# A change to a kernel

A Trainium2 kernel in Tile for eight cores. Each change is traced through the code before it is run; then its result is given, and at the end why.

## The inputs

From the reference program:

~~~python
D_MODEL = 2048
BATCH = 1
SEQ = 256
DEPTH = 2
CHUNK = 64
EPS = 1e-6
N_EVEN = (DEPTH + 1) // 2
N_ODD = DEPTH // 2
GMLP_BLOCK = 128
A_HEADS = 8
A_HEAD_DIM = D_MODEL // 2 // A_HEADS
D_A = A_HEADS * A_HEAD_DIM
POOL_WINDOWS = (2, 4, 8, 16)
B_GROUPS = len(POOL_WINDOWS)
B_GROUP_DIM = D_MODEL // 2 // B_GROUPS
D_B = B_GROUPS * B_GROUP_DIM
C_HEADS = 16
Q_LORA = 512
KV_LORA = 512
NOPE_DIM = 128
ROPE_DIM = 64
V_DIM = 128
ROPE_THETA = 10000.0
Q_BLOCK = 128
D_FF = -(-8 * D_MODEL // (3 * 256)) * 256
kernel_name = "hybrid_gmlp_pool_mla_stream_trunk"
_drawn_inputs = setup_float32
def setup_float32(seed: int = 0) -> dict:
    key = jax.random.key(0)
    ks = jax.random.split(key, 24)
    f32 = jnp.float32
    def w(k, shape, fan_in):
        return jax.random.normal(k, shape, f32) * (fan_in ** -0.5)
    def gain(k, shape):
        return 1.0 + 0.05 * jax.random.normal(k, shape, f32)
    return {
        'x': jax.random.normal(ks[0], (BATCH, SEQ, D_MODEL), f32),
        'g_mix': gain(ks[1], (DEPTH, D_MODEL)),
        'g_ffn': gain(ks[2], (DEPTH, D_MODEL)),
        'g_final': gain(ks[3], (D_MODEL,)),
        'w_in_ab': w(ks[4], (N_EVEN, D_MODEL, 2 * D_A + D_B), D_MODEL),
        'g_v': gain(ks[5], (N_EVEN, D_A)),
        'w_s': w(ks[6], (N_EVEN, A_HEADS, GMLP_BLOCK, GMLP_BLOCK), GMLP_BLOCK),
        'b_s': 1.0 + 0.1 * jax.random.normal(ks[7], (N_EVEN, A_HEADS, GMLP_BLOCK), f32),
        'w_pool': w(ks[8], (N_EVEN, B_GROUPS, B_GROUP_DIM, B_GROUP_DIM), B_GROUP_DIM),
        'pool_scale': 1.0 + 0.1 * jax.random.normal(ks[9], (N_EVEN, D_B), f32),
        'w_out_ab': w(ks[10], (N_EVEN, D_A + D_B, D_MODEL), D_A + D_B),
        'w_in_c': w(ks[11], (N_ODD, D_MODEL, Q_LORA + KV_LORA + ROPE_DIM), D_MODEL),
        'g_cq': gain(ks[12], (N_ODD, Q_LORA)),
        'g_ckv': gain(ks[13], (N_ODD, KV_LORA)),
        'w_uq': w(ks[14], (N_ODD, Q_LORA, C_HEADS * (NOPE_DIM + ROPE_DIM)), Q_LORA),
        'w_ukv': w(ks[15], (N_ODD, KV_LORA, C_HEADS * (NOPE_DIM + V_DIM)), KV_LORA),
        'w_out_c': w(ks[16], (N_ODD, C_HEADS * V_DIM, D_MODEL), C_HEADS * V_DIM),
        'w_gate': w(ks[17], (DEPTH, D_MODEL, D_FF), D_MODEL),
        'w_up': w(ks[18], (DEPTH, D_MODEL, D_FF), D_MODEL),
        'w_down': w(ks[19], (DEPTH, D_FF, D_MODEL), D_FF),
    }
def setup_float32(seed=0):
    import zlib
    import numpy as np
    out = dict(_drawn_inputs(seed))
    spreads = {}
    factors = {'g_v': 3.106, 'g_cq': 8.0, 'g_ckv': 6.845}
    for name, (base, spread) in spreads.items():
        noise = np.random.default_rng([zlib.crc32(name.encode()), seed]).standard_normal(out[name].shape)
        drawn = base * np.exp(spread * noise) if base else spread * noise
        out[name] = __import__('jax').numpy.asarray(drawn.astype(out[name].dtype))
    for name, factor in factors.items():
        out[name] = (out[name] * factor).astype(out[name].dtype)
    return out
def setup_inputs():
    return {k: jnp.asarray(v).astype(jnp.bfloat16) for k, v in setup_float32(0).items()}
~~~

## The kernel

This version passes the check below. Parts that the changes do not touch are left out, as marked.

~~~python
import numpy as np
from contextlib import ExitStack
from concourse import mybir
import concourse.bass as bass
from concourse.libnrt import PhysicalAddress, get_dma_mask_from_physical, logical_to_physical_core_id
BF = mybir.dt.bfloat16
HF = mybir.dt.float16
F32 = mybir.dt.float32
ALU = mybir.AluOpType
ACTF = mybir.ActivationFunctionType
AX = mybir.AxisListType
BACKLOG = 2.6
NSEM = 37
A8 = ("core_a", "core_b", "hbm")
GROUPS = [list(range(8))]
EPS = 1e-6
WINDOWS = (2, 4, 8, 16)
def input_shard_spec():
    return {
        "g_ffn": (None, A8),
        "g_final": (A8,),
        "g_v": (None, A8),
# ... lines 23 to 34 left out
def band_table():
    t = np.arange(256)
    out = np.zeros((4, 128, 384), np.float16)
    for g, win in enumerate(WINDOWS):
        b = np.zeros((256, 256), np.float32)
        for tt in t:
            cnt = min(tt + 1, win)
            b[max(0, tt - win + 1):tt + 1, tt] = 1.0 / cnt
            b[tt, tt] -= 1.0
        out[g, :, 0:256] = b[0:128, :]
        out[g, :, 256:384] = b[128:256, 128:256]
    return out
def rope_table():
    pos = np.arange(256, dtype=np.float32)
    inv = (10000.0 ** (-np.arange(0, 64, 2, dtype=np.float32) / 64)).astype(np.float32)
    ang = inv[:, None] * pos[None, :]
    c, s = np.cos(ang), np.sin(ang)
    cos = np.concatenate([c, c, c, c], 0)
    sin = np.concatenate([-s, s, -s, s], 0)
    key = np.stack([np.concatenate([c, c], 0).T.reshape(2, 128, 64), np.concatenate([-s, s], 0).T.reshape(2, 128, 64)], 2)
    key = key.transpose(1, 0, 2, 3).reshape(128, 256)
    return np.concatenate([cos, sin, key], 1).astype(np.float32)
def kernel(tc, ins, outs):
    nc = tc.nc
    out = outs[0]
    ET = mybir.EngineType
    es = ExitStack()
    with es:
        W = es.enter_context(tc.sbuf_pool(name="w", bufs=1))
        C = es.enter_context(tc.sbuf_pool(name="c", bufs=1))
        T = es.enter_context(tc.sbuf_pool(name="t", bufs=2))
        P = es.enter_context(tc.psum_pool(name="p", bufs=1))
# ... lines 67 to 70 left out
        def gup(nm, dt=F32):
            return P.tile([128, 512 if dt == F32 else 1024], dt, name=nm, tag="gu", bufs=6)
        def sm(nm, dt=F32):
            return P.tile([128, 512 if dt == F32 else 1024], dt, name=nm, tag="sm", bufs=2)
        SYNC = mybir.DependencyInfo(mybir.DependencyClass.Sync, mybir.DependencyReason.DATA)
        queue = []
        def ld(o, i, cost, limit=BACKLOG, after=None):
            d = nc.sync.dma_start(out=o, in_=i)
            if after is not None:
                tc.add_manual_dep(d.ins, after.ins.name, SYNC)
            queue.append((d, cost))
            total = 0.0
            for prev, c in reversed(queue):
                total += c
                if total > limit:
                    if prev is not d:
                        tc.add_manual_dep(d.ins, prev.ins.name, SYNC)
                    break
            return d
        w8 = W.tile([128, 16, 256], BF, name="xinw", tag="w_oc")
        xtw = W.tile([128, 2, 16, 128], HF, name="xtw", tag="wd0")
        xt = [xtw[:, b] for b in range(2)]
        xin = w8[:].rearrange("p k n -> p (k n)").rearrange("p (b f) -> p b f", b=2)
        eye = C.tile([128, 128], F32, name="eye")
        eyeb = C.tile([128, 128], BF, name="eyeb")
        gm = C.tile([16, 128], BF, name="gm")
        gr = C.tile([16, 128], BF, name="gr")
        gf = C.tile([128, 32], F32, name="gf")
# ... lines 99 to 104 left out
        s1 = W.tile([128, 24 * 512], BF, name="s1", tag="s1")
# ... lines 106 to 108 left out
        for kk in range(0, 16, 8):
            ld(w_in[:, kk:kk + 8, 256:384], winab[:, kk:kk + 8, bass.ds(1024 + pid * 128, 128)], 1.46, 99)
        ws_in = C.tile([128, 128], BF, name="ws_in")
        band = C.tile([128, 384], HF, name="band")
        wp = C.tile([128, 2, 128], BF, name="wp")
        bsb = C.tile([128, 128], BF, name="bsb")
        xown = C.tile([128, 2, 256], BF, name="xown")
        small = [
            lambda: nc.sync.dma_start(out=ws_in[:], in_=ins["w_s"][0, 0]),
            lambda: nc.sync.dma_start(out=band[:], in_=band_d[bass.ds((pid // 2) * 128, 128), :]),
            lambda: nc.sync.dma_start(out=wp[:], in_=ins["w_pool"][0, 0].rearrange("(k p) n -> p k n", p=128)),
            lambda: nc.sync.dma_start(out=gr[0:2, :], in_=ins["g_mix"][1, bass.ds(pid * 256, 256)].rearrange("(j p) -> j p", p=128)),
        ]
        for kk in range(0, 16, 8):
            ld(w_in[:, kk:kk + 8, 0:256], winab[:, kk:kk + 8, bass.ds(2048 + (pid // 2) * 256, 256)], 1.57, 5.0)
            small[kk // 4]()
            small[kk // 4 + 1]()
        ld(w_in[:, 0:8, 384:512], winab[:, 0:8, bass.ds(pid * 128, 128)], 1.46, 5.0)
        nc.sync.dma_start(out=bsb[:], in_=ins["b_s"][0, 0:1, :].to_broadcast([128, 128]))
        ld(w_in[:, 8:16, 384:512], winab[:, 8:16, bass.ds(pid * 128, 128)], 1.46, 5.0)
        ld(xown[:], ins["x"][0, :, bass.ds(pid * 256, 256)].rearrange("(b p) f -> p b f", p=128), 0.3)
        oab4 = ins["w_out_ab"][0].rearrange("(k p) n -> p k n", p=128)
        for kk in (8, 12, 0, 4):
            ld(w_oab[:, kk:kk + 4, :], oab4[:, kk:kk + 4, :], 0.8, 5.0)
        def load_gu(layer, after=None):
            wg = W.tile([128, 16, 704], BF, name=f"wg{layer}", tag="wg")
            wu = W.tile([128, 16, 704], BF, name=f"wu{layer}", tag="wu")
            g4 = ins["w_gate"][layer].rearrange("(k p) n -> p k n", p=128)
            u4 = ins["w_up"][layer].rearrange("(k p) n -> p k n", p=128)
            for kt in range(16):
                limit = 2.2 if kt < 7 else BACKLOG
                ld(wg[:, kt, :], g4[:, kt, :], 0.55, limit, after=after if layer == 1 and kt == 5 else None)
                ld(wu[:, kt, :], u4[:, kt, :], 0.55, limit)
            return wg, wu
        def load_wd(layer, wd):
            src = ins["w_down"][layer].rearrange("(r f) n -> r f n", r=8)
            def tail():
                for r in range(8):
                    ld(wd[16 * r:16 * r + 16, 0:4, :], src[r, 640:704, :].rearrange("(p q) n -> p q n", q=4), 0.1)
            tail()
            for i in range(5):
                for h in range(2):
                    ld(wd[:, 4 + 8 * i + 4 * h:8 + 8 * i + 4 * h, :], src[4 * h:4 * h + 4, 128 * i:128 * i + 128, :].rearrange("r p n -> p r n"), 0.8)
        zero = C.tile([128, 256], BF, name="zero")
        nc.vector.memset(zero[:], 0.0)
        wcount = [0]
        def warm(n):
            wcount[0] += 1
            pw = sm(f"warm{wcount[0]}")
            for i in range(n):
                nc.tensor.matmul(pw[:, 0:256], zero[:, 0:128], zero[:], start=i == 0, stop=i == n - 1, skip_group_check=True)
        warm(16)
        nc.scalar.preload_act_table(ACTF.Gelu_apprx_tanh)
        nc.vector.tensor_copy(eyeb[:], eye[:])
        pgr = sm("pgr", BF)
        nc.tensor.transpose(pgr[:, 0:16], gm[:], eyeb[0:16, 0:16])
        nc.vector.tensor_copy(gf[:, 0:16], pgr[:, 0:16])
        stats = []
        for i in range(2):
            st = C.tile([128, 2, 128], F32, name=f"stat{i}")
            nc.gpsimd.memset(st[:], 0.0)
            stats.append(st)
        stats = [stats[i % 2] for i in range(5)]
        qr = C.tile([128, 256], HF, name="qr")
        xa = [C.tile([128, 16, 128], HF, name=f"xa{b}") for b in range(2)]
        xb = [C.tile([128, 16, 128], HF, name=f"xb{b}", tag=f"xb{b}") for b in range(2)]
        act = [[C.tile([128, 8, 2, 128], HF, name=f"act{b}{i}") for i in range(2)] for b in range(2)]
        act4 = C.tile([128, 8, 256], HF, name="act4")
        at = C.tile([128, 4, 256], HF, name="at_tail")
# ... lines 178 to 181 left out
        vst = C.tile([128, 8, 2], F32, name="vst")
        fst = [C.tile([128, 8, 1], F32, name=f"fst{b}") for b in range(2)]
        BK = lambda b: slice(b * 128, b * 128 + 128)
        cur = {}
        def open_cc(n, shared):
            cm = tc.collective(replica_groups=GROUPS, shared_outs=shared, sems=n)
            cur["cm"] = cm
            cur["cc"] = cm.__enter__()
            cur["i"] = 0
        def close_cc():
            cur["cm"].__exit__(None, None, None)
        open_cc(NSEM, [t[:] for t in (*xa, *xb, at, *act[0], *act[1], act4, vst, *fst, stats[0], stats[1])])
        nc.gpsimd.dma_start(out=gr[2:6, :], in_=ins["g_ffn"][:, :].rearrange("l (j p) -> (l j) p", p=128))
        nc.gpsimd.dma_start(out=gr[6:7, :], in_=ins["g_v"][:, :])
        nc.gpsimd.dma_start(out=gr[7:8, :], in_=ins["pool_scale"][:, :])
        nc.gpsimd.dma_start(out=gr[8:12, :], in_=ins["g_cq"][0].rearrange("(k p) -> k p", p=128))
        nc.gpsimd.dma_start(out=gr[12:16, :], in_=ins["g_ckv"][0].rearrange("(k p) -> k p", p=128))
        epst = C.tile([128, 1], F32, name="epst")
        nc.gpsimd.memset(epst[:], EPS)
        onesf = C.tile([128, 128], F32, name="onesf")
        nc.gpsimd.memset(onesf[:], 1.0)
        onesb = C.tile([128, 128], BF, name="onesb")
        nc.gpsimd.memset(onesb[:], 1.0)
        onesD = C.tile([128, 1], F32, name="onesD")
        nc.gpsimd.memset(onesD[:], 1.0 / 2048)
        SM2 = 192.0
        indc = C.tile([128, 2], F32, name="indc")
        nc.gpsimd.memset(indc[:], 0.0)
        nc.gpsimd.memset(indc[0:8, 1:2], 1.0 / 512)
        nc.gpsimd.memset(indc[0:4, 1:2], 0.0)
        nc.gpsimd.memset(indc[0:4, 0:1], SM2 / 512)
        indk = C.tile([128, 128], F32, name="indk")
        nc.gpsimd.memset(indk[:], 0.0)
        nc.gpsimd.memset(indk[0:8, :], 1.0 / 512)
        nc.gpsimd.memset(indk[0:4, :], 0.0)
        indx = C.tile([128, 130], F32, name="indx")
        nc.gpsimd.memset(indx[:], EPS / 2048)
        nc.gpsimd.memset(indx[:, 0:1], EPS * SM2 / 2048)
        eps2 = C.tile([128, 1], F32, name="eps2")
        nc.gpsimd.memset(eps2[:], EPS * EPS)
        epsq = C.tile([128, 2], F32, name="epsq")
        nc.gpsimd.memset(epsq[:], 0.0)
        nc.gpsimd.memset(epsq[:, 0:1], EPS * EPS * (SM2 - 1) / 128)
        negt = C.tile([128, 64], BF, name="negt")
        nc.gpsimd.memset(negt[:], 0.0)
        nc.gpsimd.memset(negt[0:1, :], -1.0e30)
        indm = C.tile([128, 128], BF, name="indm")
        nc.gpsimd.memset(indm[:], 0.0)
        nc.gpsimd.memset(indm[0:1, 0:64], 1.0)
        def ag(dst, src, pat="R p f -> S p R f", **kw):
            cc = cur["cc"]
            s = cc.sems[cur["i"]]
            cur["i"] += 1
            n = cc.remote_dma_broadcast_einops(dst, src, remote_sem=s, repeat=pat, **kw)
            cc.wait_inc(s, n, acquire=[dst])
        STAT = "R p f -> S (R p) f"
        def send_points(pairs):
# ... lines 239 to 241 left out
            for arm in tc.SwitchCoreId([ET.Pool], n=128):
# ... lines 243 to 249 left out
                inc = 8 * bin(engines).count("1")
                for sem, (dst, src) in zip(sems, pairs):
                    dsts = [bass.Dst(dst[:, rank, :], rid=pa.rid, pnc=pa.pnc, write_sem=sem.sem) for pa in peers]
                    cc.remote_dma_fused([bass.RemoteDMATransfer(dma_engine_mask=engines, srcs=[bass.Src(src)], dsts=dsts)])
            def wait():
                for sem, (dst, src) in zip(sems, pairs):
                    cc.wait_inc(sem, inc, acquire=[dst])
            return wait
        def mm(o, l, r, st, sp):
            nc.tensor.matmul(o, l, r, start=st, stop=sp, skip_group_check=True)
        newton = [0]
        def rsqrt_dve(o, ms, n, scale=1.0):
            newton[0] += 1
            xx = C.tile([128, n], F32, name=f"nwx{newton[0]}", tag=f"nwx{n}", bufs=2)
            ii = C.tile([128, n], mybir.dt.int32, name=f"nwi{newton[0]}", tag=f"nwi{n}", bufs=2)
            yy = C.tile([128, n], F32, name=f"nwy{newton[0]}", tag=f"nwy{n}", bufs=2)
            nc.vector.tensor_scalar(xx[:], ms, scale, EPS, ALU.mult, ALU.add)
            nc.vector.tensor_single_scalar(ii[:], xx[:].bitcast(mybir.dt.int32), 1, op=ALU.logical_shift_right)
            nc.vector.tensor_scalar(o.bitcast(mybir.dt.int32), ii[:], -1.0, float(0x5f1ffff9), ALU.mult, ALU.add)
            for c0, c1 in ((0.703952253, 0.703952253 * 2.38924456), (0.5, 1.5)):
                nc.vector.tensor_mul(yy[:], o, o)
                nc.vector.scalar_tensor_tensor(yy[:], yy[:], -c0, xx[:], ALU.mult, ALU.mult)
                nc.vector.scalar_tensor_tensor(o, yy[:], c1, o, ALU.add, ALU.mult)
        def rsqrt_ln(o, ms, bias=None):
            nc.scalar.activation(o, ms, ACTF.Ln, bias=epst[:, 0:1] if bias is None else bias)
            nc.scalar.activation(o, o, ACTF.Exp, scale=-0.5)
        def send_stat(sqs, stat, b, nm):
            ps = sm("ss_" + nm)
            for j, s in enumerate(sqs):
                mm(ps[:, 0:128], onesb[:], s, j == 0, j == len(sqs) - 1)
            row = T.tile([1, 128], F32, name="row_" + nm, tag="row")
            nc.vector.tensor_copy(row[:], ps[0:1, 0:128])
            ag(stat[0:8, b, :], row[:], STAT)
        def diag_row(cols, nm):
            n = len(cols)
            pr = sm("row_" + nm)
            for b, col in enumerate(cols):
                dg = T.tile([128, 128], F32, name=f"dg_{nm}{b}", tag="dg", bufs=2)
                nc.vector.tensor_scalar_mul(dg[:], eye[:], col)
                mm(pr[:, BK(b)], onesf[:], dg[:], b == 0, b == n - 1)
            rs = C.tile([128, n * 128], F32, name="rsr_" + nm, tag=f"rsr{n}", bufs=4 // n)
            nc.scalar.copy(rs[:], pr[:, 0:n * 128])
            return rs
        def stat_col(stat, b, nm):
            ps = sm("col_" + nm)
            mm(ps[:, 0:1], stat[:, b, :], onesD[:], True, True)
            rc = C.tile([128, 1], F32, name="rc_" + nm)
            return ps, rc
        xss = C.tile([128, 2], F32, name="xss")
        sqx = W.tile([128, 2048], BF, name="sqx", tag="wmix")
        for b in range(2):
            if b == 0:
                nc.scalar.activation(sqx[:], xin[:, b, :], ACTF.Square, accum_out=xss[:, b:b + 1])
            for q in range(2):
                ptx = gup(f"ptx{b}{q}", BF)
                for k in range(8):
                    kt = 8 * q + k
                    nc.tensor.transpose(ptx[:, BK(k)], xin[:, b, kt * 128:kt * 128 + 128], eyeb[:])
                if b == 1 and q == 1:
                    for k in range(4, 8):
                        nc.scalar.activation(xt[b][:, 8 + k, :], ptx[:, BK(k)], ACTF.Copy, scale=gf[:, 8 + k:9 + k])
                for k in range(0, 4 if b == 1 and q == 1 else 8, 4):
                    kt = 8 * q + k
                    nc.vector.tensor_mul(xt[b][:, kt:kt + 4, :], ptx[:, k * 128:k * 128 + 512].rearrange("p (k t) -> p k t", k=4), gf[:, kt:kt + 4].unsqueeze(2).to_broadcast([128, 4, 128]))
        nc.scalar.activation(sqx[:], xin[:, 1, :], ACTF.Square, accum_out=xss[:, 1:2])
        rsc = C.tile([128, 2], F32, name="rsc")
        rsqrt_dve(rsc[:], xss[:], 2, 1.0 / 2048)
        pv_ = gup("pvv")
        for b in range(2):
            for kt in range(16):
                mm(pv_[:, BK(b)], xt[b][:, kt, :], w_in[:, kt, 256:384], b == 0 and kt == 0, kt == 15)
        vt = C.tile([128, 2, 128], F32, name="vt", tag="sB")
        vh_ = C.tile([128, 2, 128], HF, name="vh_")
        vss = C.tile([128, 2], F32, name="vss")
        vsq = C.tile([128, 2, 128], F32, name="vsq", tag="sE")
# ... lines 325 to 330 left out
        wst = C.tile([128, 128], BF, name="wst")
# ... lines 332 to 334 left out
        zt = C.tile([128, 2, 256], HF, name="zt", tag="sG")
# ... lines 336 to 341 left out
        vs2 = C.tile([128, 2], F32, name="vs2")
        rsv = C.tile([128, 2], F32, name="rsv")
# ... lines 344 to 349 left out
        def umm(k0):
            for b in range(2):
                for kt in range(k0, k0 + 8):
                    mm(pu[:, BK(b)], w_in[:, kt, 384:512], xt[b][:, kt, :], b == 0 and kt == 0, kt == 15)
        umm(0)
        pd = [gup(f"pd{c}") for c in range(2)]
        dt_ = C.tile([128, 2, 256], HF, name="dt", tag="sH")
# ... lines 357 to 362 left out
        py = gup("py")
# ... lines 364 to 367 left out
        yt = T.tile([128, 256], HF, name="yt", tag="ob")
# ... lines 369 to 371 left out
        u1 = C.tile([128, 256], F32, name="u1", tag="sC")
        ut = C.tile([128, 256], F32, name="ut", tag="sD")
# ... lines 374 to 379 left out
        mg = C.tile([128, 2, 128], F32, name="mg", tag="sE")
        atile = T.tile([128, 256], HF, name="atile", tag="ob")
# ... lines 382 to 385 left out
        res = C.tile([128, 2, 256], F32, name="res0", tag="res", bufs=2)
        resg = C.tile([128, 2, 256], F32, name="resg0", tag="resg", bufs=2)
# ... lines 388 to 394 left out
        wd0 = W.tile([128, 44, 256], BF, name="wd0", tag="wd0")
        load_wd(0, wd0)
        w_c = W.tile([128, 16, 128], BF, name="w_c")
        w_kr = W.tile([128, 16, 64], BF, name="w_kr")
# ... lines 399 to 402 left out
        w_uq = W.tile([128, 4, 384], BF, name="w_uq")
        for kk in range(0, 4, 2):
            ld(w_uq[:, kk:kk + 2, :], ins["w_uq"][0].rearrange("(k p) n -> p k n", p=128)[:, kk:kk + 2, :], 0.6)
        w_ukv = W.tile([128, 4, 512], BF, name="w_ukv")
        for kk in range(0, 4, 2):
            ld(w_ukv[:, kk:kk + 2, :], ins["w_ukv"][0].rearrange("(k p) n -> p k n", p=128)[:, kk:kk + 2, :], 0.8)
        ropet = C.tile([128, 2, 256], F32, name="ropet")
        ropek = C.tile([128, 2, 2, 64], F32, name="ropek")
        gfin = C.tile([128, 256], BF, name="gfin")
# ... lines 412 to 415 left out
        def project(late, early, gcol, gnext, dst, nm, mid=None):
            pm = [gup(f"pm{nm}{b}") for b in range(2)]
            res_o, resg_o = state["res"], state["resg"]
            res_n = C.tile([128, 2, 256], F32, name="res" + nm, tag="res", bufs=2)
            resg_n = C.tile([128, 2, 256], F32, name="resg" + nm, tag="resg", bufs=2)
            for b in range(2):
                for n, (w, r) in enumerate(early):
                    for j in range(2):
                        mm(pm[b][:, BK(j)], w[:, BK(j)], r(b), n == 0 and j == 0, False)
            sqs = []
            for b in range(2):
                for n, (w, r) in enumerate(late(b)):
                    if b == 1 and n == 20 and mid is not None:
                        mid(sqs)
                    for j in range(2):
                        mm(pm[b][:, BK(j)], w[:, BK(j)], r(b), n == 0 and j == 0 and not early, n == len(late(b)) - 1)
                pj = pm[b][:, 0:256].rearrange("p (j t) -> p j t", j=2)
                xg = T.tile([128, 2, 128], HF, name=f"xg_{nm}{b}", tag="xg")
                for j in range(2):
                    nc.vector.scalar_tensor_tensor(xg[:, j, :], pj[:, j, :], gf[:, gcol + j:gcol + j + 1], resg_o[:, j, BK(b)], ALU.mult, ALU.add)
                ag(dst[b][:].rearrange("p (r j) t -> p r (j t)", j=2), xg[:].rearrange("p j t -> p (j t)"))
                nc.vector.tensor_add(res_n[:, :, BK(b)], pj, res_o[:, :, BK(b)])
                sq = T.tile([128, 2, 128], BF, name=f"sq_{nm}{b}", tag="sq", bufs=4)
                nc.scalar.activation(sq[:], res_n[:, :, BK(b)], ACTF.Square)
                sqs.append([sq[:, j, :] for j in range(2)])
            def lazy():
                for j in range(2):
                    nc.gpsimd.tensor_scalar_mul(resg_n[:, j, :], res_n[:, j, :], gf[:, gnext + j:gnext + j + 1])
            state["res"], state["resg"], state["lazy"] = res_n, resg_n, lazy
            return sqs
# ... lines 446 to 448 left out
        SPLIT = 10
        def ffn_up(layer, wg, wu, x2, sqs, stat, nm):
            wmix = W.tile([128, 16, 128], BF, name=f"wmix{layer}", tag="wmix")
            ps = [[gup(f"pg{nm}{b}{i}") for i in range(3)] for b in range(2)]
            def mixcopy(k0, k1):
                nc.vector.tensor_copy(wmix[:, k0:k1, 0:64], wg[:, k0:k1, 640:704])
                nc.vector.tensor_copy(wmix[:, k0:k1, 64:128], wu[:, k0:k1, 640:704])
            def pairmm(b, i, kt):
                o = (i % 2) * 256
                p = ps[b][i // 2]
                x = x2[b][:, kt, :]
                mm(p[:, o:o + 128], wg[:, kt, i * 128:i * 128 + 128], x, kt == 0 and i % 2 == 0, kt == 15)
                mm(p[:, o + 128:o + 256], wu[:, kt, i * 128:i * 128 + 128], x, False, kt == 15)
            def mixmm(b, kt):
                mm(ps[b][2][:, 256:384], wmix[:, kt, :], x2[b][:, kt, :], False, kt == 15)
            def bank(b, i):
                for kt in range(SPLIT, 16):
                    pairmm(b, 2 * i, kt)
                    if i < 2:
                        pairmm(b, 2 * i + 1, kt)
                    else:
                        mixmm(b, kt)
            def finish(b, i, rs):
                p = ps[b][i][:].rearrange("p (a t) -> p a t", a=4)
                tg = T.tile([128, 2, 2, 128], HF, name=f"tg{nm}{b}{i}", tag="tg", bufs=2)
                nc.vector.tensor_mul(tg[:].rearrange("p i g t -> p (i g) t"), p, rs[:].unsqueeze(1).to_broadcast([128, 4, 128]))
                sg = T.tile([128, 2, 128], HF, name=f"sg{nm}{b}{i}", tag="sg", bufs=2)
                nc.scalar.activation(sg[:], tg[:, :, 0, :], ACTF.Silu)
                ta = T.tile([128, 2, 128], HF, name=f"a{nm}{b}{i}", tag="a", bufs=3)
# ... lines 478 to 483 left out
            def finish_last(rss):
                tm = T.tile([128, 2, 3, 128], HF, name=f"tm{nm}", tag="tm", bufs=1)
# ... lines 486 to 488 left out
                sg = T.tile([128, 2, 128], HF, name=f"sgl{nm}", tag="sg", bufs=2)
                nc.scalar.activation(sg[:], tm[:, :, 0, :], ACTF.Silu)
                ta = T.tile([128, 2, 128], HF, name=f"al{nm}", tag="a", bufs=3)
# ... lines 492 to 494 left out
                uu = T.tile([64, 2, 128], HF, name=f"uu{nm}", tag="uu", bufs=1)
                nc.scalar.copy(uu[:], tm[64:128, :, 2, :])
                sgt = T.tile([64, 2, 128], HF, name=f"sgt{nm}", tag="sgt", bufs=1)
                nc.scalar.activation(sgt[:], tm[0:64, :, 2, :], ACTF.Silu)
                tt = T.tile([64, 2, 128], HF, name=f"ta{nm}", tag="ta", bufs=1)
# ... lines 500 to 503 left out
            def some(b, k0, k1):
                for kt in range(k0, k1):
                    for i in range(5):
                        pairmm(b, i, kt)
            def norm(b):
                pcol, rc = stat_col(stat, b, f"{nm}{b}")
                if layer == 0:
                    rsqrt_dve(rc[:], pcol[:, 0:1], 1)
                else:
                    rsqrt_ln(rc[:], pcol[:, 0:1])
                cols.append(rc[:])
# ... lines 515 to 517 left out
            some(1, 0, 1)
            send_stat(sqs[1], stat, 1, f"{nm}1")
            if layer == 0:
                state["lazy"]()
# ... lines 522 to 534 left out
            for b, i in ((0, 0), (0, 1), (0, 2), (1, 2), (1, 0), (1, 1)):
                bank(b, i)
                if i < 2:
                    finish(b, i, rss[b])
                    if False:
                        waits.append(send_points(points))
                elif b == 1:
                    finish_last(rss)
            for w in waits:
                w()
        ffn_up(0, wg0, wu0, xb, sq1, stats[1], "f0")
        nc.scalar.preload_act_table_set("natural_log_exp_and_others")
        def act_tiles(b):
            p01 = [(4 + 8 * (2 * i + e) + r, act[b][i][:, r, e, :]) for i in range(2) for r in range(8) for e in range(2)]
            p4 = [(36 + r, act4[:, r, BK(b)]) for r in range(8)] + [(q, at[:, q, BK(b)]) for q in range(4)]
            return p01 + p4 if b == 0 else p4 + p01
        gsel = C.tile([128, 1], F32, name="gsel")
        vpid = nc.vector.partition_id()
        nc.vector.tensor_copy(gsel[:], gf[:, bass.ds(vpid + G_C, 1)])
        eyeh = C.tile([128, 128], HF, name="eyeh")
        nc.vector.tensor_copy(eyeh[:], eye[:])
        sq2 = project(lambda b: [(wd0[:, kt, :], lambda b, r=r: r) for kt, r in act_tiles(b)], [], G_MIX1, G_FFN + 2, xa, "2",
                      mid=lambda sqs: send_stat(sqs[0], stats[2], 0, "20"))
        w_qq = W.tile([128, 2, 4, 2, 64], BF, name="w_qq", tag="wmix")
        w_qr, w_qs = w_qq[:, 0], w_qq[:, 1]
        uqh = w_uq[:].rearrange("p k (h n) -> p k h n", h=2)
        def prep_rope_weights():
            nc.vector.tensor_copy(w_qr, uqh[:, :, :, 128:192])
            nc.scalar.copy(w_qs[:, :, :, 0:32], uqh[:, :, :, 160:192])
            nc.scalar.copy(w_qs[:, :, :, 32:64], uqh[:, :, :, 128:160])
        pck = [gup(f"pck{b}") for b in range(2)]
        sqc = []
        rc2 = C.tile([128, 2], F32, name="rc2")
        def latent(b):
            for kt in range(16):
                mm(pck[b][:, 0:128], w_c[:, kt, :], xa[b][:, kt, :], kt == 0, kt == 15)
            ctb = T.tile([128, 128], HF, name=f"ctb{b}", tag="ctb")
            nc.vector.tensor_scalar_mul(ctb[:], pck[b][:, 0:128], gsel[:, 0:1])
            ag(cbuf[b], ctb[:])
            sq = T.tile([128, 128], BF, name=f"sqc{b}", tag="sqc")
            nc.scalar.activation(sq[:], pck[b][:, 0:128], ACTF.Square)
            sqc.append(sq)
        def rope_key(b):
            for kt in range(16):
                mm(pck[b][:, 128:192], xa[b][:, kt, :], w_kr[:, kt, :], False, kt == 15)
        def stream_stat():
            pm2 = sm("col_2")
            for b in range(2):
                mm(pm2[:, b:b + 1], stats[2][:, b, :], onesD[:], b == 0, b == 1)
            rsqrt_ln(rc2[:], pm2[:, 0:2])
        pqk = [gup(f"pqk{b}") for b in range(2)]
        prv = [gup(f"prv{b}") for b in range(2)]
        qn = C.tile([128, 2, 256], HF, name="qn")
        kn = C.tile([128, 2, 256], HF, name="kn")
        kr = C.tile([128, 256], HF, name="kr")
        vb = C.tile([128, 2, 256], HF, name="vb")
        rsn = C.tile([128, 2, 130], F32, name="rsn")
        def up_q(b):
            c = cbuf[b]
            for h in range(2):
                for k in range(4):
                    mm(pqk[b][:, 256 * h:256 * h + 128], w_uq[:, k, 192 * h:192 * h + 128], c[:, k, :], k == 0 and h == 0, k == 3)
                for k in range(4):
                    mm(pqk[b][:, 256 * h + 128:256 * h + 256], w_ukv[:, k, 256 * h:256 * h + 128], c[:, 4 + k, :], False, k == 3)
        def up_rv(b):
            c = cbuf[b]
            for k in range(4):
                mm(prv[b][:, 0:128], w_qr[:, k].rearrange("p h n -> p (h n)"), c[:, k, :], k == 0, k == 3)
            for k in range(4):
                mm(prv[b][:, 128:256], w_qs[:, k].rearrange("p h n -> p (h n)"), c[:, k, :], False, k == 3)
            for k in range(4):
                vv = w_ukv[:, k, :].rearrange("p (h n) -> p h n", h=2)[:, :, 128:256]
                mm(prv[b][:, 256:512], c[:, 4 + k, :], vv, False, k == 3)
        def up_stats(b):
            pms = sm(f"pms{b}")
            sl, sx = stats[3][:, b, :], stats[2][:, b, :]
            mm(pms[:, 0:2], sl, indc[:], True, False)
            mm(pms[:, 0:2], sx, indx[:, 0:2], False, False)
            mm(pms[:, 0:2], onesf[:], epsq[:], False, True)
            mm(pms[:, 2:130], indk[:], sl, False, False)
            mm(pms[:, 2:130], indx[:, 2:130], sx, False, True)
            rsqrt_ln(rsn[:, b, :], pms[:, 0:130], eps2[:, 0:1])
        khs = [None, None]
        def key_rot(b):
            kk = T.tile([128, 3, 64], F32, name=f"kk{b}", tag="tm", bufs=1)
            kh = khs[b] = T.tile([128, 2, 64], HF, name=f"kh{b}", tag="kh", bufs=2)
            p, rc = pck[b][:, 128:192], rc2[:, b:b + 1]
            nc.vector.scalar_tensor_tensor(kk[:, 0, :], p, rc, ropek[:, b, 0, :], ALU.mult, ALU.mult)
            nc.vector.scalar_tensor_tensor(kk[:, 1, 0:32], p[:, 32:64], rc, ropek[:, b, 1, 0:32], ALU.mult, ALU.mult)
            nc.vector.scalar_tensor_tensor(kk[:, 1, 32:64], p[:, 0:32], rc, ropek[:, b, 1, 32:64], ALU.mult, ALU.mult)
            nc.vector.tensor_add(kh[:], kk[:, 0:1, :].to_broadcast([128, 2, 64]), kk[:, 1:2, :].to_broadcast([128, 2, 64]))
        def key_turn():
            pkt = sm("pkt", HF)
            for b in range(2):
                nc.tensor.transpose(pkt[:, BK(b)], khs[b][:].rearrange("p a d -> p (a d)"), eyeh[:])
            nc.scalar.copy(kr[:], pkt[:, 0:256])
        def q_evac(b):
            q4 = pqk[b][:].rearrange("p (h a t) -> p h a t", h=2, a=2)
            nc.scalar.copy(qn[:, :, BK(b)], q4[:, :, 0, :])
            q12 = T.tile([128, 2, 128], F32, name=f"q12{b}", tag="q12", bufs=1)
            nc.vector.tensor_mul(q12[:], prv[b][:, 0:256].rearrange("p (a t) -> p a t", a=2), ropet[:, :, BK(b)])
            nc.vector.tensor_add(qr[:, BK(b)], q12[:, 0, :], q12[:, 1, :])
            nc.scalar.activation(vb[:, b, :], prv[b][:, 256:512], ACTF.Copy, scale=rsn[:, b, 1:2])
        def k_evac(b):
            q4 = pqk[b][:].rearrange("p (h a t) -> p h a t", h=2, a=2)
            nc.vector.tensor_mul(kn[:, :, BK(b)], q4[:, :, 1, :], rsn[:, b, 2:130].unsqueeze(1).to_broadcast([128, 2, 128]))
        mx = C.tile([128, 2, 2], F32, name="mx")
        nm_ = C.tile([128, 2, 2], F32, name="nmx")
        ssum = C.tile([128, 2, 2], F32, name="ssum")
        rinv = C.tile([128, 2, 2], F32, name="rinv")
        pSs = [None, None]
        def scores(b):
            nk = 128 * (b + 1)
            pSs[b] = [gup(f"pS{b}{h}") for h in range(2)]
            for h in range(2):
                pS = pSs[b][h]
                mm(pS[:, 0:nk], qn[:, h, BK(b)], kn[:, h, 0:nk], True, False)
                mm(pS[:, 0:nk], qr[64 * h:64 * h + 64, BK(b)], kr[64 * h:64 * h + 64, 0:nk], False, False)
                mm(pS[:, nk - 64:nk], indm[:], negt[:], False, True)
        pts_, pt_ = [None, None], [None, None]
        def softmax_a(b):
            nk = 128 * (b + 1)
            s = [p[:, 0:nk] for p in pSs[b]]
            pt = pt_[b] = T.tile([128, 2, nk], HF, name=f"pt{b}", tag="tg", bufs=2)
            for h in range(2):
                nc.vector.reduce_max(mx[:, b, h:h + 1], s[h], axis=AX.X)
                nc.vector.tensor_scalar(nm_[:, b, h:h + 1], mx[:, b, h:h + 1], rsn[:, b, 0:1], -1.0, ALU.mult, ALU.mult)
                nc.scalar.activation(pt[:, h, :], s[h], ACTF.Exp, bias=nm_[:, b, h:h + 1], scale=rsn[:, b, 0:1], accum_out=ssum[:, b, h:h + 1])
        def softmax_b(b):
            nb = b + 1
            pts = pts_[b] = T.tile([128, 2, nb, 128], HF, name=f"pts{b}", tag="tg", bufs=2)
            for h in range(2):
                nc.vector.reciprocal(rinv[:, b, h:h + 1], ssum[:, b, h:h + 1])
                dg = T.tile([128, 128], HF, name=f"dgp{b}{h}", tag="dgp")
                nc.vector.tensor_scalar_mul(dg[:], eyeh[:], rinv[:, b, h:h + 1])
                pT = sm(f"pT{b}{h}")
                for k in range(nb):
                    mm(pT[:, BK(k)], pt_[b][:, h, BK(k)], dg[:], k == 0, True)
                src = pT[:, 0:nb * 128]
                if h == 0:
                    nc.scalar.copy(pts[:, h].rearrange("p k t -> p (k t)"), src)
                else:
                    nc.vector.tensor_copy(pts[:, h].rearrange("p k t -> p (k t)"), src)
        def attend_b(b):
            po = gup(f"po{b}")
            for h in range(2):
                for k in range(b + 1):
                    mm(po[:, BK(h)], vb[:, k, BK(h)], pts_[b][:, h, k, :], h == 0 and k == 0, k == b)
            ob = T.tile([128, 256], HF, name=f"ob{b}", tag="ob")
            nc.vector.tensor_copy(ob[:], po[:, 0:256])
            ag(ob8[b][:].rearrange("p r h t -> p r (h t)"), ob[:])
        latent(0)
        rope_key(0)
        prep_rope_weights()
        warm(4)
        send_stat(sq2[1], stats[2], 1, "21")
        send_stat([sqc[0][:]], stats[3], 0, "c0")
        latent(1)
        rope_key(1)
        send_stat([sqc[1][:]], stats[3], 1, "c1")
        c1_sent = cur["cc"].last_trigger
        w_oc = W.tile([128, 16, 256], BF, name="w_oc", tag="w_oc")
        oc4 = ins["w_out_c"][0].rearrange("(k p) n -> p k n", p=128)
        for kk in range(0, 16, 4):
            ld(w_oc[:, kk:kk + 4, :], oc4[:, kk:kk + 4, :], 0.8, after=c1_sent if kk == 0 else None)
        state["lazy"]()
        stream_stat()
        up_stats(0)
        up_q(0)
        key_rot(0)
        up_rv(0)
        k_evac(0)
        key_rot(1)
        up_q(1)
        key_turn()
        up_stats(1)
        q_evac(0)
        up_rv(1)
        k_evac(1)
        scores(0)
        q_evac(1)
        softmax_a(0)
        scores(1)
        softmax_b(0)
        softmax_a(1)
        attend_b(0)
        warm(4)
        softmax_b(1)
        attend_b(1)
        warm(6)
        wg1, wu1 = load_gu(1, cur["cc"].last_trigger)
        s1b = W.tile([128, 24 * 512], BF, name="s1b", tag="s1")
        wd1 = s1b[:, 0:44 * 256].rearrange("p (k n) -> p k n", k=44)
        load_wd(1, wd1)
        sq3 = project(lambda b: [(w_oc[:, 2 * r + h, :], lambda b, r=r, h=h: ob8[b][:, r, h, :]) for r in range(8) for h in range(2)],
                      [], G_FFN + 2, None, xb, "3")
        ffn_up(1, wg1, wu1, xb, sq3, stats[4], "f1")
        nc.scalar.preload_act_table_set("natural_log_exp_and_others")
        pf = [gup(f"pf{b}") for b in range(2)]
        for b in range(2):
            for j in range(2):
                mm(pf[b][:, BK(j)], state["res"][:, j, BK(b)], eye[:], j == 0, False)
            for n, (kt, r) in enumerate(act_tiles(b)):
                mm(pf[b][:, 0:256], r, wd1[:, kt, :], False, n == 43)
            xo = T.tile([128, 256], HF, name=f"xo{b}", tag="xg")
            fss = C.tile([128, 1], F32, name=f"fss{b}")
            fsq = T.tile([128, 256], F32, name=f"fsq{b}", tag="q12", bufs=1)
            nc.scalar.activation(fsq[:], pf[b][:, 0:256], ACTF.Square, accum_out=fss[:])
            ag(fst[b][:], fss[:])
            nc.vector.tensor_mul(xo[:], pf[b][:, 0:256], gfin[:])
            ag(xa[b][:].rearrange("p (r j) t -> p r (j t)", j=2), xo[:])
            frs = C.tile([128, 1], F32, name=f"frs{b}")
            nc.vector.reduce_sum(frs[:], fst[b][:].rearrange("p r o -> p (r o)"), axis=AX.X)
            nc.scalar.activation(frs[:], frs[:], ACTF.Ln, bias=epst[:, 0:1], scale=1.0 / 2048)
            nc.scalar.activation(frs[:], frs[:], ACTF.Exp, scale=-0.5)
            yo = C.tile([128, 2048], BF, name=f"yo{b}", tag=f"xb{b}")
            xaf = xa[b][:].rearrange("p k t -> p (k t)")
            rows = out[0, b * 128:b * 128 + 128, :]
            nc.vector.tensor_scalar_mul(yo[:, 0:768], xaf[:, 0:768], frs[:])
            nc.sync.dma_start(out=rows[:, 0:768], in_=yo[:, 0:768])
            nc.scalar.activation(yo[:, 1536:2048], xaf[:, 1536:2048], ACTF.Copy, scale=frs[:, 0:1])
            nc.vector.tensor_scalar_mul(yo[:, 768:1536], xaf[:, 768:1536], frs[:])
            nc.scalar.dma_start(out=rows[:, 768:2048], in_=yo[:, 768:2048])
        close_cc()
~~~

## The check

Each version is built for the chip and then run in the instruction-level simulator with its race detector on. The run must end, and the outputs must be finite and agree with the reference within bounds. A version can fail by a data race, a semaphore race, a deadlock, NaN or inf, wrong values, a read of memory that it has not written, or a refusal by the build. The simulator fills memory that was never written with NaN and refuses most reads of bytes that still belong to an earlier tile. Tile gives a tile its slot at its first write; tiles of one tag take their slots in the order in which the code first writes them, while other ready work may be reordered; a deadlock over slots is found when the kernel is built.

## Change 1, to the kernel above

~~~diff
--- before.py
+++ after.py
@@ -142,13 +142,12 @@
             return wg, wu
         def load_wd(layer, wd):
             src = ins["w_down"][layer].rearrange("(r f) n -> r f n", r=8)
-            def tail():
-                for r in range(8):
-                    ld(wd[16 * r:16 * r + 16, 0:4, :], src[r, 640:704, :].rearrange("(p q) n -> p q n", q=4), 0.1)
-            tail()
             for i in range(5):
                 for h in range(2):
+                    r = 2 * i + h
                     ld(wd[:, 4 + 8 * i + 4 * h:8 + 8 * i + 4 * h, :], src[4 * h:4 * h + 4, 128 * i:128 * i + 128, :].rearrange("r p n -> p r n"), 0.8)
+                    if r < 8:
+                        ld(wd[16 * r:16 * r + 16, 0:4, :], src[r, 640:704, :].rearrange("(p q) n -> p q n", q=4), 0.1)
         zero = C.tile([128, 256], BF, name="zero")
         nc.vector.memset(zero[:], 0.0)
         wcount = [0]
@@ -167,8 +166,9 @@
         for i in range(2):
             st = C.tile([128, 2, 128], F32, name=f"stat{i}")
             nc.gpsimd.memset(st[:], 0.0)
+            if i == 0:
+                nc.gpsimd.memset(st[32:33], 1.0)
             stats.append(st)
-        stats = [stats[i % 2] for i in range(5)]
         qr = C.tile([128, 256], HF, name="qr")
         xa = [C.tile([128, 16, 128], HF, name=f"xa{b}") for b in range(2)]
         xb = [C.tile([128, 16, 128], HF, name=f"xb{b}", tag=f"xb{b}") for b in range(2)]
@@ -205,23 +205,18 @@
         onesD = C.tile([128, 1], F32, name="onesD")
         nc.gpsimd.memset(onesD[:], 1.0 / 2048)
         SM2 = 192.0
-        indc = C.tile([128, 2], F32, name="indc")
-        nc.gpsimd.memset(indc[:], 0.0)
-        nc.gpsimd.memset(indc[0:8, 1:2], 1.0 / 512)
-        nc.gpsimd.memset(indc[0:4, 1:2], 0.0)
-        nc.gpsimd.memset(indc[0:4, 0:1], SM2 / 512)
-        indk = C.tile([128, 128], F32, name="indk")
-        nc.gpsimd.memset(indk[:], 0.0)
-        nc.gpsimd.memset(indk[0:8, :], 1.0 / 512)
-        nc.gpsimd.memset(indk[0:4, :], 0.0)
-        indx = C.tile([128, 130], F32, name="indx")
-        nc.gpsimd.memset(indx[:], EPS / 2048)
-        nc.gpsimd.memset(indx[:, 0:1], EPS * SM2 / 2048)
-        eps2 = C.tile([128, 1], F32, name="eps2")
-        nc.gpsimd.memset(eps2[:], EPS * EPS)
-        epsq = C.tile([128, 2], F32, name="epsq")
-        nc.gpsimd.memset(epsq[:], 0.0)
-        nc.gpsimd.memset(epsq[:, 0:1], EPS * EPS * (SM2 - 1) / 128)
+        ind = C.tile([128, 130], F32, name="ind")
+        nc.gpsimd.memset(ind[:], 0.0)
+        nc.gpsimd.memset(ind[0:16, 1:130], 1.0 / 512)
+        nc.gpsimd.memset(ind[0:12, 1:130], 0.0)
+        nc.gpsimd.memset(ind[0:12, 0:1], SM2 / 512)
+        nc.gpsimd.memset(ind[0:8, 1:130], EPS / 2048)
+        nc.gpsimd.memset(ind[0:8, 0:1], EPS * SM2 / 2048)
+        nc.gpsimd.memset(ind[32:33, 1:130], EPS * EPS)
+        nc.gpsimd.memset(ind[32:33, 0:1], EPS * EPS * SM2)
+        ind8 = C.tile([128, 1], F32, name="ind8")
+        nc.gpsimd.memset(ind8[:], 0.0)
+        nc.gpsimd.memset(ind8[0:8, :], 1.0 / 2048)
         negt = C.tile([128, 64], BF, name="negt")
         nc.gpsimd.memset(negt[:], 0.0)
         nc.gpsimd.memset(negt[0:1, :], -1.0e30)
@@ -273,13 +268,13 @@
         def rsqrt_ln(o, ms, bias=None):
             nc.scalar.activation(o, ms, ACTF.Ln, bias=epst[:, 0:1] if bias is None else bias)
             nc.scalar.activation(o, o, ACTF.Exp, scale=-0.5)
-        def send_stat(sqs, stat, b, nm):
+        def send_stat(sqs, stat, b, nm, row0=0):
             ps = sm("ss_" + nm)
             for j, s in enumerate(sqs):
                 mm(ps[:, 0:128], onesb[:], s, j == 0, j == len(sqs) - 1)
             row = T.tile([1, 128], F32, name="row_" + nm, tag="row")
             nc.vector.tensor_copy(row[:], ps[0:1, 0:128])
-            ag(stat[0:8, b, :], row[:], STAT)
+            ag(stat[row0:row0 + 8, b, :], row[:], STAT)
         def diag_row(cols, nm):
             n = len(cols)
             pr = sm("row_" + nm)
@@ -554,7 +549,7 @@
         eyeh = C.tile([128, 128], HF, name="eyeh")
         nc.vector.tensor_copy(eyeh[:], eye[:])
         sq2 = project(lambda b: [(wd0[:, kt, :], lambda b, r=r: r) for kt, r in act_tiles(b)], [], G_MIX1, G_FFN + 2, xa, "2",
-                      mid=lambda sqs: send_stat(sqs[0], stats[2], 0, "20"))
+                      mid=lambda sqs: send_stat(sqs[0], stats[0], 0, "20"))
         w_qq = W.tile([128, 2, 4, 2, 64], BF, name="w_qq", tag="wmix")
         w_qr, w_qs = w_qq[:, 0], w_qq[:, 1]
         uqh = w_uq[:].rearrange("p k (h n) -> p k h n", h=2)
@@ -580,7 +575,7 @@
         def stream_stat():
             pm2 = sm("col_2")
             for b in range(2):
-                mm(pm2[:, b:b + 1], stats[2][:, b, :], onesD[:], b == 0, b == 1)
+                mm(pm2[:, b:b + 1], stats[0][:, b, :], ind8[:], b == 0, b == 1)
             rsqrt_ln(rc2[:], pm2[:, 0:2])
         pqk = [gup(f"pqk{b}") for b in range(2)]
         prv = [gup(f"prv{b}") for b in range(2)]
@@ -607,13 +602,10 @@
                 mm(prv[b][:, 256:512], c[:, 4 + k, :], vv, False, k == 3)
         def up_stats(b):
             pms = sm(f"pms{b}")
-            sl, sx = stats[3][:, b, :], stats[2][:, b, :]
-            mm(pms[:, 0:2], sl, indc[:], True, False)
-            mm(pms[:, 0:2], sx, indx[:, 0:2], False, False)
-            mm(pms[:, 0:2], onesf[:], epsq[:], False, True)
-            mm(pms[:, 2:130], indk[:], sl, False, False)
-            mm(pms[:, 2:130], indx[:, 2:130], sx, False, True)
-            rsqrt_ln(rsn[:, b, :], pms[:, 0:130], eps2[:, 0:1])
+            mm(pms[:, 0:2], stats[0][:, b, :], ind[:, 0:2], True, True)
+            mm(pms[:, 2:130], ind[:, 2:130], stats[0][:, b, :], False, True)
+            nc.scalar.activation(rsn[:, b, :], pms[:, 0:130], ACTF.Ln)
+            nc.scalar.activation(rsn[:, b, :], rsn[:, b, :], ACTF.Exp, scale=-0.5)
         khs = [None, None]
         def key_rot(b):
             kk = T.tile([128, 3, 64], F32, name=f"kk{b}", tag="tm", bufs=1)
@@ -631,9 +623,11 @@
         def q_evac(b):
             q4 = pqk[b][:].rearrange("p (h a t) -> p h a t", h=2, a=2)
             nc.scalar.copy(qn[:, :, BK(b)], q4[:, :, 0, :])
+        def r_evac(b):
             q12 = T.tile([128, 2, 128], F32, name=f"q12{b}", tag="q12", bufs=1)
             nc.vector.tensor_mul(q12[:], prv[b][:, 0:256].rearrange("p (a t) -> p a t", a=2), ropet[:, :, BK(b)])
             nc.vector.tensor_add(qr[:, BK(b)], q12[:, 0, :], q12[:, 1, :])
+        def v_evac(b):
             nc.scalar.activation(vb[:, b, :], prv[b][:, 256:512], ACTF.Copy, scale=rsn[:, b, 1:2])
         def k_evac(b):
             q4 = pqk[b][:].rearrange("p (h a t) -> p h a t", h=2, a=2)
@@ -645,26 +639,26 @@
         pSs = [None, None]
         def scores(b):
             nk = 128 * (b + 1)
-            pSs[b] = [gup(f"pS{b}{h}") for h in range(2)]
+            pSs[b] = gup(f"pS{b}")
             for h in range(2):
-                pS = pSs[b][h]
-                mm(pS[:, 0:nk], qn[:, h, BK(b)], kn[:, h, 0:nk], True, False)
-                mm(pS[:, 0:nk], qr[64 * h:64 * h + 64, BK(b)], kr[64 * h:64 * h + 64, 0:nk], False, False)
-                mm(pS[:, nk - 64:nk], indm[:], negt[:], False, True)
+                o = h * nk
+                mm(pSs[b][:, o:o + nk], qn[:, h, BK(b)], kn[:, h, 0:nk], h == 0, False)
+                mm(pSs[b][:, o:o + nk], qr[64 * h:64 * h + 64, BK(b)], kr[64 * h:64 * h + 64, 0:nk], False, False)
+                mm(pSs[b][:, o + nk - 64:o + nk], indm[:], negt[:], False, True)
         pts_, pt_ = [None, None], [None, None]
         def softmax_a(b):
             nk = 128 * (b + 1)
-            s = [p[:, 0:nk] for p in pSs[b]]
+            s3 = pSs[b][:, 0:2 * nk].rearrange("p (h k) -> p h k", h=2)
             pt = pt_[b] = T.tile([128, 2, nk], HF, name=f"pt{b}", tag="tg", bufs=2)
+            nc.vector.reduce_max(mx[:, b, :], s3, axis=AX.X)
+            nc.vector.tensor_scalar(nm_[:, b, :], mx[:, b, :], rsn[:, b, 0:1], -1.0, ALU.mult, ALU.mult)
             for h in range(2):
-                nc.vector.reduce_max(mx[:, b, h:h + 1], s[h], axis=AX.X)
-                nc.vector.tensor_scalar(nm_[:, b, h:h + 1], mx[:, b, h:h + 1], rsn[:, b, 0:1], -1.0, ALU.mult, ALU.mult)
-                nc.scalar.activation(pt[:, h, :], s[h], ACTF.Exp, bias=nm_[:, b, h:h + 1], scale=rsn[:, b, 0:1], accum_out=ssum[:, b, h:h + 1])
+                nc.scalar.activation(pt[:, h, :], s3[:, h, :], ACTF.Exp, bias=nm_[:, b, h:h + 1], scale=rsn[:, b, 0:1], accum_out=ssum[:, b, h:h + 1])
         def softmax_b(b):
             nb = b + 1
             pts = pts_[b] = T.tile([128, 2, nb, 128], HF, name=f"pts{b}", tag="tg", bufs=2)
+            nc.vector.reciprocal(rinv[:, b, :], ssum[:, b, :])
             for h in range(2):
-                nc.vector.reciprocal(rinv[:, b, h:h + 1], ssum[:, b, h:h + 1])
                 dg = T.tile([128, 128], HF, name=f"dgp{b}{h}", tag="dgp")
                 nc.vector.tensor_scalar_mul(dg[:], eyeh[:], rinv[:, b, h:h + 1])
                 pT = sm(f"pT{b}{h}")
@@ -687,48 +681,53 @@
         rope_key(0)
         prep_rope_weights()
         warm(4)
-        send_stat(sq2[1], stats[2], 1, "21")
-        send_stat([sqc[0][:]], stats[3], 0, "c0")
+        send_stat(sq2[1], stats[0], 1, "21")
+        send_stat([sqc[0][:]], stats[0], 0, "c0", 8)
         latent(1)
-        rope_key(1)
-        send_stat([sqc[1][:]], stats[3], 1, "c1")
+        up_q(0)
+        send_stat([sqc[1][:]], stats[0], 1, "c1", 8)
         c1_sent = cur["cc"].last_trigger
         w_oc = W.tile([128, 16, 256], BF, name="w_oc", tag="w_oc")
         oc4 = ins["w_out_c"][0].rearrange("(k p) n -> p k n", p=128)
         for kk in range(0, 16, 4):
             ld(w_oc[:, kk:kk + 4, :], oc4[:, kk:kk + 4, :], 0.8, after=c1_sent if kk == 0 else None)
         state["lazy"]()
+        rope_key(1)
+        up_stats(0)
         stream_stat()
-        up_stats(0)
-        up_q(0)
+        up_rv(0)
         key_rot(0)
-        up_rv(0)
         k_evac(0)
+        q_evac(0)
+        up_q(1)
+        r_evac(0)
+        up_stats(1)
         key_rot(1)
-        up_q(1)
         key_turn()
-        up_stats(1)
-        q_evac(0)
+        k_evac(1)
+        q_evac(1)
+        scores(0)
         up_rv(1)
-        k_evac(1)
-        scores(0)
-        q_evac(1)
         softmax_a(0)
+        r_evac(1)
         scores(1)
+        v_evac(0)
+        softmax_a(1)
+        warm(6)
         softmax_b(0)
-        softmax_a(1)
+        v_evac(1)
         attend_b(0)
-        warm(4)
+        warm(8)
         softmax_b(1)
         attend_b(1)
-        warm(6)
+        warm(12)
         wg1, wu1 = load_gu(1, cur["cc"].last_trigger)
         s1b = W.tile([128, 24 * 512], BF, name="s1b", tag="s1")
         wd1 = s1b[:, 0:44 * 256].rearrange("p (k n) -> p k n", k=44)
         load_wd(1, wd1)
         sq3 = project(lambda b: [(w_oc[:, 2 * r + h, :], lambda b, r=r, h=h: ob8[b][:, r, h, :]) for r in range(8) for h in range(2)],
                       [], G_FFN + 2, None, xb, "3")
-        ffn_up(1, wg1, wu1, xb, sq3, stats[4], "f1")
+        ffn_up(1, wg1, wu1, xb, sq3, stats[1], "f1")
         nc.scalar.preload_act_table_set("natural_log_exp_and_others")
         pf = [gup(f"pf{b}") for b in range(2)]
         for b in range(2):
~~~

### Trace

1. The diff, in order.
   - `load_wd`: `tail()` goes; each tail DMA into `wd[16r:16r+16, 0:4]` follows a large piece, guarded by `r < 8`.
   - Stats: tile 0 gets 1.0 in partition 32; the five-entry alias list goes.
   - Constants: `indc`, `indk`, `indx`, `eps2`, `epsq` become `ind` [128,130] and `ind8` [128,1].
   - `send_stat` gains `row0`; sends for "2" and "c" both go to `stats[0]`, "c" in rows 8:16.
   - `stream_stat` uses `ind8`; `up_stats` has two matmuls and Ln without bias.
   - `q_evac` splits into `q_evac`, `r_evac`, `v_evac`.
   - `scores` puts both heads in one `gu` bank; `softmax_a` and `softmax_b` take two-column operations.
   - The attention calls are reordered, the `warm` counts change, and f1 uses `stats[1]`.

2. `load_wd`. `r = 2 * i + h` runs 0,1 at i=0, 4,5 at i=2, and 8,9 at i=4, where the guard skips. Tails 0 to 7 are therefore loaded once each, covering partitions 0:128 of columns 0:4. Large pieces cover 4:8 up to 40:44. All 44 columns are written. `ld` adds dependencies only towards earlier DMAs, so no cycle arises.

3. Does a stale index into `stats` remain? Printed uses are `stats[0]`, `stats[1]` and the shared list `stats[0], stats[1]`. The printed sites that used 2, 3 and 4 are all changed. In the left-out parts of `ffn_up` the tile is the parameter `stat`.

4. Does partition 32 spoil a sum? `stat_col` multiplies by `onesD`, 1/2048 on all 128 partitions, so it must not see the 1.0. `ffn_up` gets `stats[1]` both times, and the memset is under `if i == 0`. `stream_stat` reads `stats[0]` with `ind8`, zero outside 0:8, so rows 8:16 and 32 drop out. `stats[1]` receives only rows 0:8 (default `row0`), and its other rows stay zero.

5. The values of `ind`, replayed. Rows 0:16, columns 1:130 become 1/512; rows 0:12 there become 0; column 0 of rows 0:12 becomes SM2/512; rows 0:8 become EPS/2048 and EPS·SM2/2048; row 32 becomes EPS² and EPS²·SM2. Final state: rows 8:12 have SM2/512 in column 0 only, rows 12:16 have 1/512 in columns 1:130 only.
   Old column 0 was SM2/512 on ranks 0-3, EPS·SM2/2048 on x, `epsq` summed over 128 ones = EPS²(SM2-1), plus bias EPS²: the total is EPS²·SM2. New row 32 gives the same. Column 1 and columns 2:130 also agree. The memsets start at partition 0 or 32 in SBUF, and their overlaps are dependencies that Tile tracks.

6. `up_stats` bits. The first matmul, `True, True`, clears the bank and writes columns 0:2. The second has start False on columns 2:130, whose bits are clear, so it overwrites. The Trainium skill's PSUM page gives this rule: without `first_mm`, a clear bit means overwrite, and the clearing spans the whole 2 KiB bank in the written quadrants. Shapes are [128,128]ᵀ×[128,2] and [128,128]ᵀ×[128,128]. Ln sees positive sums in all 130 columns, and rows never sent are zero (row 32 is 1.0) rather than unwritten.

7. Are all rows of `stats[0]` settled when read? The sends are "20" (in `mid`), "21", "c0", "c1", each closing with `cc.wait_inc(s, n, acquire=[dst])`. The first readers, `up_stats(0)` and `stream_stat`, stand after "c1" in the code. No printed read lies between sends, so no remote write to another row meets a read. Row 32 and the zeros are written before `open_cc`. The number of `ag` calls is unchanged, so the semaphore indices keep within 37.

8. Reuse of `stats[1]` by f1 across cores. A peer's f1 statistic follows its project 3, which needs `ob8` from every core. Each core's attention follows project 2, which needs every core's f0 activations, scaled by `rss` from the f0 reads of `stats[1]`. The chain orders those reads before the new write.

9. `up_q(0)` now precedes the "c1" matmul on TensorE. It needs `cbuf[0]` from all cores, sent in `latent(0)`, earlier on each core and independent of c1. No circular wait arises.

10. `gu` slots, six, in first-write order: pck0, pck1, pqk0, prv0, pqk1, pS0, then prv1, pS1, po0, po1. prv1 is seventh; pck0 ends at `key_rot(0)`, emitted earlier. pS1 can follow pck1, ended by `key_rot(1)`. po0 can follow pqk0, ended by `k_evac(0)` and `q_evac(0)`; po1 can follow prv0, ended by `v_evac(0)`, which precedes `attend_b(0)`. Every release is earlier in the code.

11. Tag "tg", two slots, changed order: pt0, pt1, pts0, pts1. Does pts0 deadlock? Its first write, the scalar copy for h=0, needs pt0 released, and pt0's last reader is the h=1 matmul into pT01, which comes after that copy in the code. That matmul needs dg01 (second `dgp` buffer, from VectorE) and a second `sm` slot. The `sm` order is pms1, pkt, warm, pT00, pT01: pT01 can follow the warm tile, which has no reader. Nothing there needs pts0. Only ScalarE waits; VectorE's queue reaches dg01 before its own pts0 copy, and TensorE proceeds. pts1 can follow pts0, whose last readers, the matmuls of `attend_b(0)`, come before pT10. Even with each engine in code order it resolves.

12. `scores` in one bank. For b=1, o is 0 and 256 with nk=256: 512 fp32, exactly 2 KiB. Start is set only for h=0; h=1 finds clear bits and overwrites, then adds. The mask lands at o+nk-64. Do row tiles collide? K=64 at partitions 0:64 and at 64:128 now share a bank, but the mask matmul of h=0 and the first matmul of h=1, both K=128, stand between. They occupy all row groups, and the TensorE page says matmuls start and complete in program order. The two half-array tiles therefore have no overlap.

13. Operands by name. `scores(0)` reads qn, kn, qr, kr from `q_evac(0)`, `k_evac(0)`, `r_evac(0)`, `key_turn`; all precede it. `scores(1)` follows `r_evac(1)`, which follows `up_rv(1)`. `key_rot(1)` follows `rope_key(1)` and `stream_stat`. `attend_b(0)` needs `vb[:,0]` from `v_evac(0)`, and `attend_b(1)` needs `v_evac(1)` too; both come earlier. `rsn[:,b]` is written before each use.

14. Softmax forms. `reduce_max` of [128,2,nk] over X gives [128,2]; the `nm_` and `rinv` columns match. Each has one PSUM tensor input on VectorE, which is legal.

15. Weighing. The riskiest new access is pts0's first write against pt0's late release; the h=1 matmul, which has its own `dgp` and `sm` slots, closes it. Next is the shared score bank, closed by `h == 0` as the only start. No printed line yields a fault; the left-out lines could still name a removed constant, though nothing printed suggests so. The forecast is a pass.

Verdict before the run: it passes the check (chance of passing: 86 in 100).

### Result

The version failed with a data race.

~~~text
concourse.bass_interp.WorkerRaceCondition: Worker process crashed during simulation: 1 (exit code 1), 2 (exit code 1), 3 (exit code 1), 4 (exit code 1), 5 (exit code 1), 6 (exit code 1), 7 (exit code 1), 8 (exit code 1)
Worker 1 raised bass_rust.PsumBankConflict: PSUM bank conflict (core 0): PE WRITE(pS0_1543) and the earlier PE WRITE(pS0_1543) both use PSUM bank 4, partitions 0-31, and nothing orders them: the earlier instruction is PE instruction #1810 and engine PE is only synchronized with PE instructions through #1806. PSUM collision: two Tensor Engine matmuls from different row tiles (stationary operands at SBUF partitions 0 and 64, tiling mode 64x128) write the same PSUM bank quadrant (partitions 0-127 and 0-127) without ordering. The PE array runs different row tiles of one tiling mode concurrently; o [cut]
Prior Instruction I-1545 :  PE Matmult wait:S[Activation_88]>=41 out=[dt.float32@pS0_1543_set:[[512, 128], [1, 128]]] in=[dt.float16@kr_1344_set:[[256, 64], [1, 128]], dt.float16@qr_172_set:[[256, 64], [1, 128]]] start_tensor_calc=False stop_tensor_calc=False tile_size=(64, 128) tile_position=(0, 0) ldweights=False  layer=timed_kernel
Current Instruction I-1548 :  PE Matmult out=[dt.float32@pS0_1543_set+128:[[512, 128], [1, 128]]] in=[dt.float16@kr_1344_set+16384:[[256, 64], [1, 128]], dt.float16@qr_172_set+16384:[[256, 64], [1, 128]]] start_tensor_calc=False stop_tensor_calc=False tile_size=(64, 128) tile_position=(64, 0) ldweights=False  layer=timed_kernel
Prior Instruction Traceback:
File "kernel.py", line 709, in kernel
scores(0)
File "kernel.py", line 646, in scores
mm(pSs[b][:, o:o + nk], qr[64 * h:64 * h + 64, BK(b)], kr[64 * h:64 * h + 64, 0:nk], False, False)
File "kernel.py", line 254, in mm
nc.tensor.matmul(o, l, r, start=st, stop=sp, s
~~~

## Trying a fix

In `scores(0)` the rope matmul of head 0 (I-1545, tile_position (0, 0)) and that of head 1 (I-1548, (64, 0)) write columns 0:128 and 128:256 of `pS0_1543`, both in bank 4. The earlier one is PE #1810, while PE is synchronized only through #1806. `gup(f"pS{b}")` brought both into one bank; before, each head had its own. Step 12 relied on the mask of head 0 and the K=128 product of head 1 standing between, but queue order gives no completion wait, and Tile adds none between these two TensorE writes of one tile. The message is cut after "concurrently; o". A repair can part the row tiles by bank or wait for completion. One tile per head needs no wait. `scores(1)` shares the slip and the cure; no other printed matmul starts its operands at partition 64.

~~~diff
--- before.py
+++ after.py
@@ -640,19 +640,20 @@
         def scores(b):
             nk = 128 * (b + 1)
-            pSs[b] = gup(f"pS{b}")
+            pSs[b] = [gup(f"pS{b}{h}") for h in range(2)]
             for h in range(2):
-                o = h * nk
-                mm(pSs[b][:, o:o + nk], qn[:, h, BK(b)], kn[:, h, 0:nk], h == 0, False)
-                mm(pSs[b][:, o:o + nk], qr[64 * h:64 * h + 64, BK(b)], kr[64 * h:64 * h + 64, 0:nk], False, False)
-                mm(pSs[b][:, o + nk - 64:o + nk], indm[:], negt[:], False, True)
+                pS = pSs[b][h]
+                mm(pS[:, 0:nk], qn[:, h, BK(b)], kn[:, h, 0:nk], True, False)
+                mm(pS[:, 0:nk], qr[64 * h:64 * h + 64, BK(b)], kr[64 * h:64 * h + 64, 0:nk], False, False)
+                mm(pS[:, nk - 64:nk], indm[:], negt[:], False, True)
         pts_, pt_ = [None, None], [None, None]
         def softmax_a(b):
             nk = 128 * (b + 1)
-            s3 = pSs[b][:, 0:2 * nk].rearrange("p (h k) -> p h k", h=2)
+            s = [p[:, 0:nk] for p in pSs[b]]
             pt = pt_[b] = T.tile([128, 2, nk], HF, name=f"pt{b}", tag="tg", bufs=2)
-            nc.vector.reduce_max(mx[:, b, :], s3, axis=AX.X)
+            for h in range(2):
+                nc.vector.reduce_max(mx[:, b, h:h + 1], s[h], axis=AX.X)
             nc.vector.tensor_scalar(nm_[:, b, :], mx[:, b, :], rsn[:, b, 0:1], -1.0, ALU.mult, ALU.mult)
             for h in range(2):
-                nc.scalar.activation(pt[:, h, :], s3[:, h, :], ACTF.Exp, bias=nm_[:, b, h:h + 1], scale=rsn[:, b, 0:1], accum_out=ssum[:, b, h:h + 1])
+                nc.scalar.activation(pt[:, h, :], s[h], ACTF.Exp, bias=nm_[:, b, h:h + 1], scale=rsn[:, b, 0:1], accum_out=ssum[:, b, h:h + 1])
         def softmax_b(b):
             nb = b + 1
~~~

Each head's row tile now writes its own live bank, as in the passing kernel. Two more `gu` tiles enter the six slots. If `pS11` must follow `prv0`, it waits for `v_evac(0)`, later in the code but independent of `scores(1)`; `pqk1` is also released earlier. No wait circle results. A fault in the merged statistics or the `tg` order could still show. Chance of passing: 82 in 100.

The patched version passed the check.

The run confirms that one bank per head ends the conflict and that the merged statistics, the "tg" order and the two added `gu` tiles pass the check; the patched version was not run on a chip. It cures the fault and adds no wait between the two row tiles. It gives up the shared score bank and the single two-head `reduce_max`; the two-column `nm_` and `rinv` stay. No hunk was tested alone, and no other printed place needs mending.

## Why change 1 failed

The rule that decides the case is in the message and on the PSUM page of the Trainium skill: different row tiles must not write one bank at once, and software must order them. Disjoint columns do not help. The separate `pS{b}{h}` tiles, hence separate banks, protected the same half-array operands before the change.

Harm on a chip is unclear (not run). For such row tiles overlapping in one bank and quadrant, the skill reports a collision error at four or more fp32 columns per matmul and silently wrong sums at one or two. Here two K=128 matmuls lie between, and the TensorE page says matmuls start and complete in order; whether that separation suffices is not settled by this run.

The trace in hindsight. Step 12 went wrong. It asked exactly the right question, "Do row tiles collide?", saw that the two half-height products "now share a bank", and closed it with "the TensorE page says matmuls start and complete in program order".

That takes queue order for the synchronization that a shared bank needs. The printed slices `qr[64 * h:64 * h + 64, BK(b)]` and the single `gup(f"pS{b}")` were enough to raise the doubt, and nothing in `scores` makes the second half-array matmul wait on the first.

Step 15 repeats the error: `h == 0` as the only start settles the written-bits, not concurrent access to the bank, so its "No printed line yields a fault" is false as well. Step 14 has a harmless slip: only `reduce_max` reads PSUM, while the `nm_` and `rinv` operations read SBUF tiles; all three are legal. The counts of steps 2, 5 and 10 hold for the failing version: 44 columns, the EPS²·SM2 sum, and prv1 as the seventh `gu` tile. In the patched version `pS01` is the seventh and prv1 the eighth.

To carry over. When a change packs into one PSUM bank, on the same 32-partition quadrants, matmuls of one tiling mode whose operands start at different partitions with K below 128, treat them as different row tiles: let the later one wait for the earlier one's completion, or give them separate banks; queue order, and full-height matmuls in between, did not satisfy the checker.
